# A change to a kernel

A Trainium2 kernel in Tile. Each change is traced through the code before it is run; then its result is given, and at the end why.

## The inputs

From the reference program:

~~~python
D_MODEL = 2048
BATCH = 1
SEQ = 256
DEPTH = 1
HEAD_DIM = 128
N_HEADS_TOTAL = D_MODEL // HEAD_DIM
N_HEADS_MOBA = N_HEADS_TOTAL // 2
N_HEADS_SB = N_HEADS_TOTAL - N_HEADS_MOBA
W_MOBA = N_HEADS_MOBA * HEAD_DIM
W_SB = N_HEADS_SB * HEAD_DIM
D_MIX = W_MOBA + W_SB
D_FF = -(-8 * D_MODEL // (3 * 256)) * 256
MOBA_BLOCK = 256
MOBA_TOPK = 3
MOBA_Q_CHUNK = 32
SB_Q_BLOCK = 128
ROPE_THETA = 500000.0
ROT_DIM = HEAD_DIM // 4
RMS_EPS = 1e-6
FFN_RES_SCALE = 0.5
kernel_name = "hybrid_moba_stickbreaking_macaron_block"
_drawn_inputs = setup_inputs
def setup_inputs(seed: int = 0) -> dict:
    key = jax.random.key(seed)
    ks = jax.random.split(key, 20)
    def w(k, shape, fan_in):
        return jax.random.normal(k, shape, jnp.float32) * (fan_in ** -0.5)
    def gain(k, n):
        return 1.0 + 0.02 * jax.random.normal(k, (DEPTH, n), jnp.float32)
    return {
        "x": jax.random.normal(ks[0], (BATCH, SEQ, D_MODEL), jnp.float32),
        "ffn1_pre_g": gain(ks[1], D_MODEL),
        "ffn1_w_gate": w(ks[2], (DEPTH, D_MODEL, D_FF), D_MODEL),
        "ffn1_w_up": w(ks[3], (DEPTH, D_MODEL, D_FF), D_MODEL),
        "ffn1_w_down": w(ks[4], (DEPTH, D_FF, D_MODEL), D_FF),
        "ffn1_post_g": gain(ks[5], D_MODEL),
        "mix_pre_g": gain(ks[6], D_MODEL),
        "w_in": w(ks[7], (DEPTH, D_MODEL, 3 * D_MIX), D_MODEL),
        "moba_out_g": gain(ks[8], W_MOBA),
        "sb_out_g": gain(ks[9], W_SB),
        "w_out": w(ks[10], (DEPTH, D_MIX, D_MODEL), D_MIX),
        "mix_post_g": gain(ks[11], D_MODEL),
        "ffn2_pre_g": gain(ks[12], D_MODEL),
        "ffn2_w_gate": w(ks[13], (DEPTH, D_MODEL, D_FF), D_MODEL),
        "ffn2_w_up": w(ks[14], (DEPTH, D_MODEL, D_FF), D_MODEL),
        "ffn2_w_down": w(ks[15], (DEPTH, D_FF, D_MODEL), D_FF),
        "ffn2_post_g": gain(ks[16], D_MODEL),
    }
def setup_inputs(seed=0):
    import zlib
    import numpy as np
    out = dict(_drawn_inputs(seed))
    spreads = {}
    factors = {'ffn1_pre_g': 3.313,
     'ffn1_post_g': 4.795,
     'mix_pre_g': 2.767,
     'moba_out_g': 24.58,
     'sb_out_g': 23.548,
     'mix_post_g': 11.931,
     'ffn2_pre_g': 20.59,
     'ffn2_post_g': 36.637}
    for name, (base, spread) in spreads.items():
        noise = np.random.default_rng([zlib.crc32(name.encode()), seed]).standard_normal(out[name].shape)
        drawn = base * np.exp(spread * noise) if base else spread * noise
        out[name] = __import__('jax').numpy.asarray(drawn.astype(out[name].dtype))
    for name, factor in factors.items():
        out[name] = (out[name] * factor).astype(out[name].dtype)
    return out
~~~

## The kernel

This version passes the check below. Parts that the changes do not touch are left out, as marked.

~~~python
from collections import deque
from contextlib import ExitStack
import numpy as np
import concourse.bass as bass
import concourse.tile as tile
from concourse import mybir
from concourse._compat import with_exitstack
F32 = mybir.dt.float32
F32R = mybir.dt.float32r
I32 = mybir.dt.int32
AF = mybir.ActivationFunctionType
ALU = mybir.AluOpType
AX = mybir.AxisListType
P = 128
T = 256
NT = T // P
D = 2048
KD = D // P
FF = 5632
KF = FF // P
HD = 128
NH = 8
CH = 512
NC = D // CH
ROT = 32
THETA = 500000.0
EPS = 1e-6
NEG = -1.0e30
RSQRT0 = float(0x5F3759DF)
SCALE = HD ** -0.5
G_MIXPRE, G_F2PRE, G_MOBA, G_SB, G_END = 0, 16, 32, 40, 48
M_TRI, M_NEGD, M_NEGS, M_COS, M_SIN, M_END = 0, 128, 512, 896, 1152, 1408
def constants():
# ... lines 34 to 43 left out
    ang = (np.arange(T, dtype=np.float32)[:, None] * freq.astype(np.float32)[None, :]).T
    cos, sin = np.cos(ang), np.sin(ang)
    m[:ROT, M_COS:M_COS + T] = np.concatenate([cos, cos])
    m[:ROT, M_SIN:M_SIN + T] = np.concatenate([-sin, sin])
    return c, m
class Weights:
    RAW, PARTS, WIDTH = 3, 3, 1024
    def __init__(self, nc, pool):
        self.nc, self.pool = nc, pool
        self.blocks, self.raw, self.pieces, self.parts = [], {}, [], {}
        self.loaded = self.split = 0
    def add(self, w, k0, nk, c0, cols):
        b = len(self.blocks)
        src = w[k0 * P:(k0 + nk) * P, c0:c0 + cols].rearrange("(k p) f -> p k f", p=P)
        self.blocks.append((src, nk, cols))
        step = self.WIDTH // cols
        ids = []
        for k in range(0, nk, step):
            ids.append(len(self.pieces))
            self.pieces.append((b, k, min(step, nk - k), cols))
        return ids
    def load_to(self, i):
        while self.loaded <= min(i, len(self.blocks) - 1):
            src, nk, cols = self.blocks[self.loaded]
            t = self.pool.tile([P, nk, cols], F32, tag="raw", name=f"raw{self.loaded}", bufs=self.RAW)
# ... lines 69 to 86 stand in the diff
        return self.parts.pop(i)
@with_exitstack
def hybrid_layer(ctx: ExitStack, tc: tile.TileContext, a):
    nc = tc.nc
    const = ctx.enter_context(tc.tile_pool(name="const", bufs=1))
    big = ctx.enter_context(tc.tile_pool(name="big", bufs=1))
    wpool = ctx.enter_context(tc.tile_pool(name="wpool", bufs=2))
    tmp = ctx.enter_context(tc.tile_pool(name="tmp", bufs=2))
    psum = ctx.enter_context(tc.tile_pool(name="psum", bufs=8, space=bass.MemoryType.PSUM))
    def bank(name):
        return psum.tile([P, 512], F32, tag="ps", name=name)
    W = Weights(nc, wpool)
    todo = deque()
    def step(n=1):
        for _ in range(min(n, len(todo))):
            todo.popleft()()
    plan = {}
    def plan_ffn(n):
        wg, wu, wd = (a[f"ffn{n}_w_{x}"] for x in ("gate", "up", "down"))
        for fp in range(KF // 2):
            c0 = fp * 2 * P
            if fp == 0:
                plan["gu", n, fp] = []
                for c in range(4):
                    for j, w in ((0, wg), (1, wu)):
                        plan["gu", n, fp] += [(j, 4 * c, i) for i in W.add(w, 4 * c, 4, c0, 2 * P)]
            else:
                plan["gu", n, fp] = [
                    (j, 8 * b + 4 * s, i) for j, w in ((0, wg), (1, wu)) for b in range(2)
                    for s, i in enumerate(W.add(w, 8 * b, 8, c0, 2 * P))
                ]
        for half in range(2):
            plan["down", n, half] = [i for b in range(KF // 2) for i in W.add(wd, 2 * b, 2, half * 1024, 1024)]
    def plan_mix():
        for g in (1, 0):
            b0 = g * 3 * NH
            for half in range(2):
                plan["v", g, half] = [
                    (4 * b + 2 * s, i) for b in range(4)
                    for s, i in enumerate(W.add(a["w_in"], 4 * b, 4, (b0 + 2 * NH) * P + half * 512, 512))
                ]
            for hp in range(NH // 2):
                for j in range(2):
                    c0 = (b0 + j * NH + 2 * hp) * P
# ... lines 131 to 139 stand in the diff
    nc.scalar.preload_act_table(AF.Silu)
    ident = const.tile([P, P], F32, name="ident")
    graw1 = tmp.tile([KD, P], F32, tag="acc", name="graw1")
    graw = tmp.tile([G_END, P], F32, tag="acc", name="graw")
    xn = const.tile([P, NT, D], F32, name="xn")
    xv = a["x"].rearrange("(t p) d -> p t d", p=P)
    def load_x(c, t):
        nc.sync.dma_start(xn[:, t, c * CH:(c + 1) * CH], xv[:, t, c * CH:(c + 1) * CH])
    load_x(0, 0)
    nc.scalar.dma_start(ident, a["ident"])
    nc.scalar.dma_start(graw1, a["ffn1_pre_g"].rearrange("o (k p) -> (o k) p", p=P))
    W.load_to(0)
    load_x(0, 1)
    W.load_to(1)
    load_x(1, 0)
    load_x(1, 1)
    W.load_to(2)
    for c in (2, 3):
        for t in range(NT):
            load_x(c, t)
    for off, name in ((G_MIXPRE, "mix_pre_g"), (G_F2PRE, "ffn2_pre_g"), (G_MOBA, "moba_out_g"), (G_SB, "sb_out_g")):
        g = a[name].rearrange("o (k p) -> (o k) p", p=P)
        nc.gpsimd.dma_start(graw[off:off + g.shape[0], :], g)
    G1 = const.tile([P, KD], F32, name="G1")
    G = const.tile([P, G_END], F32, name="G")
    ones = const.tile([P, P], F32, name="ones")
    nc.vector.memset(ones, 1.0)
    def turn_gains(dst, src, n):
# ... lines 168 to 179 stand in the diff
        order.enter_context(tc.manual_schedule(engines={nc.tensor.engine, nc.vector.engine, nc.scalar.engine, nc.gpsimd.engine}))
    def run_all(steps):
        for f in steps:
            f()
    def weave(xs, ys):
        for m in range(max(len(xs), len(ys))):
            run_all(xs[m:m + 1])
            run_all(ys[m:m + 1])
    def rsqrt(v, s):
        h, u, y = (s[:, j:j + 1] for j in range(3))
        more = [
            lambda: nc.vector.tensor_scalar(u, y, y, h, op0=ALU.mult, op1=ALU.mult),
            lambda: nc.vector.scalar_tensor_tensor(y, u, 1.5, y, op0=ALU.add, op1=ALU.mult),
        ]
        return y, [
            lambda: nc.vector.tensor_scalar(y.bitcast(I32), v.bitcast(I32), -0.5, RSQRT0, op0=ALU.mult, op1=ALU.add),
# ... lines 196 to 203 stand in the diff
            nc.scalar.activation(d, src, AF.Square, accum_out=self.ss[:, t, c:c + 1])
        def rstd(self, t):
            s = tmp.tile([P, 6], F32, tag="st", name=f"rs_{self.name}{t}", bufs=6)
            tot, base, v = (s[:, j:j + 1] for j in (3, 4, 5))
# ... lines 208 to 216 stand in the diff
            self.name, self.n = name, 0
            self.acc = tmp.tile([P, T], F32, tag="acc", name=f"acc_{name}")
        def add(self, src):
            if self.n == 0:
                nc.scalar.activation(self.acc, src, AF.Square)
            else:
                sq = tmp.tile([P, T], F32, tag="right", name="sqf")
                nc.scalar.activation(sq, src, AF.Square)
                nc.gpsimd.tensor_add(self.acc, self.acc, sq)
            self.n += 1
        def rstd(self, n):
            ps = bank(f"ss_{self.name}")
            z = []
            for t in range(NT):
                nc.tensor.matmul(ps[:, t:t + 1], self.acc[:, t * P:(t + 1) * P], ones[:, 0:1], start=True, stop=True)
            steps = []
            for t in range(NT):
                s = tmp.tile([P, 6], F32, tag="st", name=f"rs_{self.name}{t}", bufs=6)
                nc.vector.tensor_scalar(s[:, 4:5], ps[:, t:t + 1], 1.0 / n, EPS, op0=ALU.mult, op1=ALU.add)
                y, more = rsqrt(s[:, 4:5], s)
                z.append(y)
# ... lines 238 to 243 stand in the diff
            lambda: nc.vector.scalar_tensor_tensor(
                dst[:, 1, :], src, gain, dst[:, 0, :].bitcast(F32), op0=ALU.mult, op1=ALU.subtract),
        )
    class Pre:
        def __init__(self, tag, gains, name, post=None):
            self.tag = tag
            self.xg = big.tile([P, KD, 2, T], F32R, tag=tag, name=f"xg_{name}")
            self.gains, self.name, self.post = gains, name, post
            self.sq = RowSq(f"pre_{name}")
            self.ready = set()
        def update(self, c, t, eng=None):
# ... lines 255 to 265 stand in the diff
                self.update(c, t)
            his, los = [], []
            for b in range(2):
                ks = range(4 * c + 2 * b, 4 * c + 2 * b + 2)
                ps = bank(f"xt_{self.name}{c}{b}")
                for j, k in enumerate(ks):
                    for h, t in enumerate(ts):
                        nc.tensor.transpose(ps[:, (w * j + h) * P:(w * j + h + 1) * P], xn[:, t, k * P:(k + 1) * P], ident)
                for j, k in enumerate(ks):
                    dst = self.xg[:, k, :, slice(ts[0] * P, (ts[-1] + 1) * P)]
                    hi, lo = split_rows(dst, ps[:, w * j * P:w * (j + 1) * P], self.gains[:, k:k + 1])
                    his.append(hi)
                    los.append(lo)
            return his, los
        def group(self, c, ts=(0, 1)):
            for steps in self.turn(c, ts):
                run_all(steps)
        def squares(self, c):
            for t in range(NT):
                self.sq.add(t, c, xn[:, t, c * CH:(c + 1) * CH])
        def columns(self):
            self.z = []
            for t in range(NT):
                z, before, after = self.sq.rstd(t)
# ... lines 290 to 300 stand in the diff
            k = k0 + j
            x = xs(k)
            for f, p in enumerate(ps):
                wh, wl = (w[:, j, f * P:(f + 1) * P] for w in (hi, lo))
                if only is None:
                    nc.tensor.matmul(p, wh, x, start=k == 0, stop=False)
                else:
                    sl = slice(only * P, (only + 1) * P)
                    p2 = p.rearrange("p (s t) -> p s t", s=2)
# ... lines 310 to 330 stand in the diff
                k, part = parts[m]
                mm_tok(ps[t], part, 0, x_of(k), t, k == 0, k == n - 1)
            end(ps, mm, ids[n - 1])
        else:
# ... lines 335 to 368 stand in the diff
        nc.scalar.copy(t, ps[:, T:])
        s = tmp.tile([P, T], F32, tag=tag, name=tag)
# ... lines 371 to 395 stand in the diff
            big.tile([P, m, 2, T], F32R, tag=tag, name=f"h{tag}{n}") for m, tag in zip((16, 16, 8, 4), tags)
        ]
        h_of = lambda ft: hparts[ft // 16][:, ft % 16] if ft < 40 else hparts[3][:, ft - 40]
        xs = lambda k: pre.xg[:, k]
        def gate(ps, g):
            def run():
                s = join(ps, "g")
                nc.vector.tensor_mul(s, s, pre.R)
                nc.scalar.activation(s, s, AF.Silu)
                g.append(s)
            return run
        def up(ps, g, ft):
            def run():
                u = join(ps, "u")
                nc.vector.tensor_mul(u, u, pre.R)
                nc.vector.tensor_mul(u, u, g[0])
                d = h_of(ft)
                nc.scalar.copy(d[:, 0, :], u)
# ... lines 414 to 445 stand in the diff
            pre.columns()
            todo.append(pre.spread)
        for fp in range(KF // 2):
            ps = [[bank(f"p0{n}_{fp}_{f}") for f in range(2)], None]
            ids = plan["gu", n, fp]
            if (n, fp) == (1, 2):
                turn_gains(G, graw, G_END)
            if fp == 0:
                ps[1] = [bank(f"p1{n}_{fp}_{f}") for f in range(2)]
                first_pair(ps, ids)
            else:
                for j, k0, i in ids:
                    ps[j] = ps[j] or [bank(f"p1{n}_{fp}_{f}") for f in range(2)]
                    mm_feat(ps[j], k0, W.get(i), xs)
                    step()
                    if fp == 1:
                        step()
            for f in range(2):
# ... lines 464 to 480 stand in the diff
    mix = {}
# ... lines 482 to 490 stand in the diff
    tri = mixc[:, M_TRI:M_TRI + P]
    negd = mixc[:, M_NEGD:M_NEGD + 3 * P]
    negs = mixc[:, M_NEGS:M_NEGS + 3 * P]
    cosv = mixc[:ROT, M_COS:M_COS + T]
    sinv = mixc[:ROT, M_SIN:M_SIN + T]
    xs = lambda k: pre.xg[:, k]
    qk = big.tile([P, 2, 2, NH, T], F32, tag="B", name="qk")
    vt = big.tile([P, 2, NT, NH * HD], F32, tag="C", name="vt")
    at = big.tile([P, 5, 3 * P], F32, tag="E", name="at")
    om = None
# ... lines 501 to 533 stand in the diff
                pre.squares(c)
            nc.scalar.preload_act_table_set("natural_log_exp_and_others")
            order.close()
            nc.gpsimd.dma_start(mixc, a["mconsts"])
            pre.columns()
            todo.append(pre.spread)
        for t in range(NT):
            nc.scalar.activation(vt[:, g, t, half * 512:(half + 1) * 512], pv[t], AF.Copy, scale=pre.z[t])
    def put_qk(ps, g, j, h):
        def run():
            s = join(ps, "g")
            q = qk[:, g, j, h, :]
            nc.vector.tensor_mul(q, s, pre.R)
            if g == 0:
                sh = tmp.tile([ROT, T], F32, tag="right", name="sh")
                nc.vector.stream_shuffle(sh, q[:ROT], swap)
                nc.gpsimd.tensor_mul(sh, sh, sinv)
                nc.gpsimd.tensor_mul(q[:ROT], q[:ROT], cosv)
                nc.gpsimd.tensor_add(q[:ROT], q[:ROT], sh)
        return run
    def out_head(g, h, p, ss):
        def run():
            po = bank(f"po{g}{h}")
# ... lines 557 to 563 stand in the diff
        q, k = qk[:, 0, 0, h, :], qk[:, 0, 1, h, :]
        e, p = at[:, h % 2], at[:, 2 + h % 2]
        halves = ((0, slice(0, P)), (1, slice(P, 3 * P)))
        def scores():
            sp = bank(f"sp{h}")
            nc.tensor.matmul(sp[:, :P], q[:, :P], k[:, :P], start=True, stop=True)
            nc.tensor.matmul(sp[:, P:3 * P], q[:, P:], k, start=True, stop=True)
            nc.vector.tensor_add(e, sp[:, :3 * P], negd)
            st = tmp.tile([P, 4, 2], F32, tag="sst", name="sst")
            for t, sl in halves:
                nc.vector.reduce_max(st[:, 0, t:t + 1], e[:, sl], axis=AX.X)
            nc.vector.tensor_scalar_mul(st[:, 1, :], st[:, 0, :], -SCALE)
            for t, sl in halves:
                nc.scalar.activation(e[:, sl], e[:, sl], AF.Exp, bias=st[:, 1, t:t + 1], scale=SCALE, accum_out=st[:, 2, t:t + 1])
            nc.vector.reciprocal(st[:, 3, :], st[:, 2, :])
            for t, sl in halves:
                nc.vector.tensor_scalar_mul(e[:, sl], e[:, sl], st[:, 3, t:t + 1])
        def turn():
            pt = bank(f"pt{h}")
            for j in range(3):
                nc.tensor.transpose(pt[:, j * P:(j + 1) * P], e[:, j * P:(j + 1) * P], ident)
            nc.scalar.copy(p, pt[:, :3 * P])
        return scores, turn, out_head(0, h, p, ss)
    def stick(h, ss):
        q, k = qk[:, 1, 0, h, :], qk[:, 1, 1, h, :]
        z, sp, e = at[:, h % 2], at[:, 2 + h % 2], at[:, 4]
        def logs():
            zp = bank(f"zp{h}")
            nc.tensor.matmul(zp[:, :T], k[:, :P], q, start=True, stop=True)
            nc.tensor.matmul(zp[:, T:3 * P], k[:, P:], q[:, P:], start=True, stop=True)
            nc.vector.scalar_tensor_tensor(z, zp[:, :3 * P], SCALE, negs, op0=ALU.mult, op1=ALU.add)
            nc.scalar.activation(e, z, AF.Abs)
            nc.scalar.activation(e, e, AF.Exp, scale=-1.0)
            nc.scalar.activation(e, e, AF.Ln, bias=1.0)
            nc.vector.scalar_tensor_tensor(sp, z, 0.0, e, op0=ALU.max, op1=ALU.add)
        def weigh():
            ps = bank(f"st{h}")
            nc.tensor.matmul(ps[:, :3 * P], tri, sp, start=True, stop=False)
            nc.tensor.matmul(ps[:, P:T], ones, sp[:, T:], start=False, stop=True)
            nc.vector.tensor_sub(z, z, ps[:, :3 * P])
# ... lines 604 to 616 stand in the diff
                    mm_feat(ps, k0, W.get(i), xs)
                    step(2)
                for f in range(1, -1, -1):
                    todo.appendleft(put_qk(ps[f], g, j, 2 * hp + f))
# ... lines 621 to 652 stand in the diff
        nc.sync.dma_start(ov[:, t, c * CH:(c + 1) * CH], xn[:, t, c * CH:(c + 1) * CH])
    def end_f2(post, take):
        def end(ps, mm, last):
            ordered()
            for m in range(3):
# ... lines 658 to 664 stand in the diff
            for c, eng in ((0, None), (2, nc.gpsimd), (1, None), (3, nc.gpsimd)):
# ... lines 666 to 672 stand in the diff
        return end
    ffn(2, mix["pre2"], "DACE", "ffn2_post_g", end_f2)
_INS = [
    "x", "ffn1_pre_g", "ffn1_w_gate", "ffn1_w_up", "ffn1_w_down", "ffn1_post_g", "mix_pre_g", "w_in", "moba_out_g",
    "sb_out_g", "w_out", "mix_post_g", "ffn2_pre_g", "ffn2_w_gate", "ffn2_w_up", "ffn2_w_down", "ffn2_post_g",
]
def kernel(**inputs):
    import concourse.bacc as _bacc
    from concourse.bass_utils import run_bass_kernel_spmd as _run
    nc = _bacc.Bacc("TRN2", target_bir_lowering=False, num_devices=1)
    arrays, args = {}, {}
    for name in _INS:
        v = np.ascontiguousarray(inputs[name])
        if v.ndim == 3:
            v = v[0]
        arrays[f"in_{name}_dram"] = v
        args[name] = nc.dram_tensor(f"in_{name}_dram", v.shape, mybir.dt.from_np(v.dtype), kind="ExternalInput").ap()
    for name, c in zip(("ident", "mconsts"), constants()):
        arrays[f"{name}_dram"] = c
        args[name] = nc.dram_tensor(f"{name}_dram", c.shape, F32, kind="ExternalInput").ap()
    args["out"] = nc.dram_tensor("out_dram", (T, D), F32, kind="ExternalOutput").ap()
# ... lines 694 to 696 left out
    return r.results[0]["out_dram"].reshape(1, T, D)
~~~

## The check

Each version is built for the chip and then run in the instruction-level simulator with its race detector on. The run must end, and the outputs must be finite and agree with the reference within bounds. A version can fail by a data race, a semaphore race, a deadlock, NaN or inf, wrong values, a read of memory that it has not written, or a refusal by the build. The simulator fills memory that was never written with NaN and refuses most reads of bytes that still belong to an earlier tile. Tile gives a tile its slot at its first write; tiles of one tag take their slots in the order in which the code first writes them, while other ready work may be reordered; a deadlock over slots is found when the kernel is built.

## Change 1, to the kernel above

~~~diff
--- before.py
+++ after.py
@@ -69,18 +69,22 @@
             self.nc.sync.dma_start(t, src)
             self.raw[self.loaded] = t
             self.loaded += 1
-    def split_to(self, i, low=None):
+    def split_next(self):
+        n = self.split
+        b, k, nk, cols = self.pieces[n]
+        self.load_to(b)
+        raw = self.raw[b][:, k:k + nk, :]
+        hi = self.pool.tile([P, nk, cols], F32R, tag="whi", name=f"whi{n}", bufs=self.PARTS)
+        lo = self.pool.tile([P, nk, cols], F32R, tag="wlo", name=f"wlo{n}", bufs=self.PARTS)
+        self.nc.scalar.copy(hi, raw)
+        self.parts[n] = (hi, lo, nk)
+        self.split += 1
+        def low(eng, k0=0, k1=nk):
+            eng.tensor_sub(lo[:, k0:k1], raw[:, k0:k1], hi[:, k0:k1].bitcast(F32))
+        return low, lambda eng: low(eng, 0, nk // 2), lambda eng: low(eng, nk // 2, nk)
+    def split_to(self, i, eng=None):
         while self.split <= min(i, len(self.pieces) - 1):
-            n = self.split
-            b, k, nk, cols = self.pieces[n]
-            self.load_to(b)
-            raw = self.raw[b][:, k:k + nk, :]
-            hi = self.pool.tile([P, nk, cols], F32R, tag="whi", name=f"whi{n}", bufs=self.PARTS)
-            lo = self.pool.tile([P, nk, cols], F32R, tag="wlo", name=f"wlo{n}", bufs=self.PARTS)
-            self.nc.scalar.copy(hi, raw)
-            (low or self.nc.vector).tensor_sub(lo, raw, hi.bitcast(F32))
-            self.parts[n] = (hi, lo, nk)
-            self.split += 1
+            self.split_next()[0](eng or self.nc.vector)
     def get(self, i, ahead=PARTS - 1):
         self.split_to(i + ahead)
         self.load_to(self.pieces[i][0] + self.RAW - 1)
@@ -131,9 +135,10 @@
                     plan["qk", g, hp, j] = [
                         (8 * b + 4 * s, i) for b in range(2) for s, i in enumerate(W.add(a["w_in"], 8 * b, 8, c0, 2 * P))
                     ]
-        for g in (1, 0):
-            for half in range(2):
-                plan["o", g, half] = [i for b in range(NH // 2) for i in W.add(a["w_out"], g * NH + 2 * b, 2, half * 1024, 1024)]
+        for half in range(2):
+            plan["o", half] = [
+                i for g in (1, 0) for b in range(NH // 2) for i in W.add(a["w_out"], g * NH + 2 * b, 2, half * 1024, 1024)
+            ]
     plan_ffn(1)
     plan_mix()
     plan_ffn(2)
@@ -168,12 +173,10 @@
         gp = bank("gp")
         nc.tensor.transpose(gp[:, :n], src, ident[:n, :n])
         nc.vector.tensor_copy(dst, gp[:, :n])
-    def row_gain(name, factor=1.0):
+    def row_gain(name):
         g = a[name]
         t = const.tile([P, D], F32, tag="rows", name=f"r_{name}")
         nc.gpsimd.dma_start(t, bass.AP(tensor=g.tensor, offset=g.offset, ap=[[0, P], [1, D]]))
-        if factor != 1.0:
-            nc.gpsimd.tensor_scalar_mul(t, t, factor)
         return t
     order = ExitStack()
     def ordered():
@@ -196,8 +199,8 @@
             lambda: nc.vector.tensor_scalar_mul(h, v, -0.5),
         ] + more * 3
     class RowSq:
-        def __init__(self, name):
-            self.name = name
+        def __init__(self, name, half=False):
+            self.name, self.m = name, 4.0 if half else 1.0
             self.ss = tmp.tile([P, NT, NC], F32, tag="ssq", name=f"ssq_{name}")
         def add(self, t, c, src):
             d = tmp.tile([P, CH], F32, tag="sq", name="sqd", bufs=1)
@@ -208,9 +211,9 @@
             y, steps = rsqrt(v, s)
             return y, [
                 lambda: nc.vector.reduce_sum(tot, self.ss[:, t, :NC - 1], axis=AX.X),
-                lambda: nc.vector.tensor_scalar(base, tot, 1.0 / D, EPS, op0=ALU.mult, op1=ALU.add),
+                lambda: nc.vector.tensor_scalar(base, tot, self.m / D, self.m * EPS, op0=ALU.mult, op1=ALU.add),
             ], [
-                lambda: nc.vector.tensor_scalar(v, self.ss[:, t, NC - 1:], 1.0 / D, base, op0=ALU.mult, op1=ALU.add),
+                lambda: nc.vector.tensor_scalar(v, self.ss[:, t, NC - 1:], self.m / D, base, op0=ALU.mult, op1=ALU.add),
             ] + steps
     class FeatSq:
         def __init__(self, name):
@@ -238,6 +241,13 @@
                 steps.append(more)
             weave(*steps)
             return z
+    def along(z, name):
+        pr = bank(f"pr_{name}")
+        for t in range(NT):
+            nc.tensor.matmul(pr[:, t * P:(t + 1) * P], z[t].to_broadcast([P, P]), ident, start=True, stop=True)
+        R = tmp.tile([P, T], F32, tag="R", name=f"R_{name}")
+        nc.vector.tensor_copy(R, pr[:, :T])
+        return R
     def split_rows(dst, src, gain):
         return (
             lambda: nc.scalar.activation(dst[:, 0, :], src, AF.Copy, scale=gain),
@@ -255,11 +265,6 @@
             if self.post and (c, t) not in self.ready:
                 self.post.update(c, t, eng)
                 self.ready.add((c, t))
-        def settle(self):
-            self.post.finish()
-            for c in (2, 3):
-                for t in range(NT):
-                    self.update(c, t, None if c == 2 else nc.gpsimd)
         def turn(self, c, ts=(0, 1)):
             w = len(ts)
             for t in ts:
@@ -290,11 +295,7 @@
                 self.z.append(z)
                 run_all(before + after)
         def spread(self):
-            pr = bank(f"pr_{self.name}")
-            for t in range(NT):
-                nc.tensor.matmul(pr[:, t * P:(t + 1) * P], self.z[t].to_broadcast([P, P]), ident, start=True, stop=True)
-            self.R = tmp.tile([P, T], F32, tag="R", name=f"R_{self.name}")
-            nc.vector.tensor_copy(self.R, pr[:, :T])
+            self.R = along(self.z, self.name)
     def mm_feat(ps, k0, part, xs, only=None):
         hi, lo, nk = part
         for j in range(nk):
@@ -310,21 +311,22 @@
                     nc.tensor.matmul(p2[:, :, sl], wh, x[:, :, sl], start=k == 0 and only == 0, stop=False)
                 if only != 0:
                     nc.tensor.matmul(p[:, :T], wl, x[:, 0, :], start=False, stop=k == KD - 1)
-    def mm_tok(ps, part, j, x, t, first, last):
+    def mm_tok(ps, part, j, x, t, first, last, terms=(0, 1, 2)):
         hi, lo, _ = part
         xh, xl = (x[:, s, t * P:(t + 1) * P] for s in range(2))
         for cs in [[c] for c in range(len(ps))] if last else [range(len(ps))]:
-            for n, (y, w) in enumerate(((xh, hi), (xh, lo), (xl, hi))):
+            for n in terms:
+                y, w = ((xh, hi), (xh, lo), (xl, hi))[n]
                 for c in cs:
                     nc.tensor.matmul(ps[c], y, w[:, j, c * CH:(c + 1) * CH], start=first and n == 0, stop=last and n == 2)
-    def product(name, ids, x_of, done, end=None):
+    def product(name, ids, x_of, done, end=None, busy=1):
         ps = [[bank(f"{name}_{t}{c}") for c in range(2)] for t in range(NT)]
         n = len(ids)
         for k in range(n - 3 if end else n):
             part = W.get(ids[k])
             for t in range(NT):
                 mm_tok(ps[t], part, 0, x_of(k), t, k == 0, k == n - 1)
-            step()
+            step(busy)
         if end:
             parts = [(n - 3 + m, W.get(ids[n - 3 + m], 2 - m)) for m in range(3)]
             def mm(t, m):
@@ -335,34 +337,71 @@
             for t in range(NT):
                 for c in range(2):
                     done(t, c, ps[t][c])
-    def handover(post, take, before, pre_of):
+    def take_over(pre, mm, ids, need):
+        parts = [W.get(ids[m], 2 - m) for m in range(3)]
+        mm(0, parts[0], 0)
+        his, los10 = pre.turn(1, (0,))
+        run_all(his)
+        steps, others = pre.pending
+        weave(steps, others + los10[:need])
+        pre.update(0, 1)
+        pre.update(1, 1, nc.gpsimd)
+        mm(1, parts[1], 0)
+        mm(2, parts[2], 0)
+        pre.post.finish(2)
+        his, los = pre.turn(0, (1,))
+        run_all(his)
+        run_all(los)
+        run_all(los10[need:])
+        mm(0, parts[0], 1)
+        _, low0, low1 = W.split_next()
+        pre.post.finish()
+        low0(nc.vector)
+        low1(nc.gpsimd)
+        his, los = pre.turn(1, (1,))
+        run_all(his)
+        run_all(los)
+        mm(1, parts[1], 1)
+        W.split_next()[0](nc.gpsimd)
+        pre.update(2, 0)
+        pre.update(2, 1)
+        mm(2, parts[2], 1)
+        W.split_to(ids[0] + 5)
+        pre.update(3, 0, nc.gpsimd)
+        pre.update(3, 1, nc.gpsimd)
+    def handover(post, take, make):
         def end(ps, mm, last):
             ordered()
             for m in range(3):
                 mm(0, m)
             take(0, 0, ps[0][0])
             take(0, 1, ps[0][1])
-            run_all(post.column(0))
-            before()
-            pre = pre_of()
+            for steps in post.column(0):
+                run_all(steps)
+            pre = make()
             mm(1, 0)
             pre.update(0, 0)
-            W.split_to(last + 1, nc.gpsimd)
+            post.hold(2, 0, ps[0][0])
+            W.split_next()[0](nc.gpsimd)
+            post.hold(3, 0, ps[0][1])
             pre.update(1, 0)
             mm(1, 1)
-            W.split_to(last + 2, nc.gpsimd)
+            _, low10, low11 = W.split_next()
+            low11(nc.gpsimd)
             mm(1, 2)
-            post.finish(1)
             take(1, 0, ps[1][0])
             his, los = pre.turn(0, (0,))
             run_all(his[:2])
+            before, after = post.column(1)
+            run_all(before)
             run_all(los[:2])
+            low10(nc.vector)
             take(1, 1, ps[1][1])
             run_all(his[2:])
-            weave(post.column(1), los[2:])
-            W.split_to(last + 3, nc.gpsimd)
-            pre.update(0, 1)
-            pre.update(1, 1)
+            _, low0, low1 = W.split_next()
+            low1(nc.gpsimd)
+            weave(after[:4], [lambda: None] * 2 + los[2:])
+            pre.pending = after[4:], [lambda: low0(nc.vector)]
         return end
     def join(ps, tag):
         t = tmp.tile([P, T], F32, tag="right", name="right")
@@ -371,25 +410,38 @@
         nc.vector.tensor_add(s, ps[:, :T], t)
         return s
     class Post:
-        def __init__(self, name, fg):
-            self.fg, self.sq = fg, RowSq(f"post_{name}")
+        def __init__(self, name, fg, half=False):
+            self.fg, self.sq = fg, RowSq(f"post_{name}", half)
             self.z, self.late = {}, []
         def column(self, t):
             self.z[t], before, after = self.sq.rstd(t)
-            return before + after
+            return before, after
         def update(self, c, t, eng=None):
             sl = slice(c * CH, (c + 1) * CH)
             x, f = xn[:, t, sl], self.fg[:, t, sl]
             if eng is None:
                 nc.vector.scalar_tensor_tensor(x, f, self.z[t], x, op0=ALU.mult, op1=ALU.add)
             else:
-                eng.tensor_scalar_mul(f, f, self.z[t])
+                nc.scalar.activation(f, f, AF.Copy, scale=self.z[t])
                 nc.gpsimd.tensor_add(x, x, f)
         def scale(self, c, t, src, rows):
             sl = slice(c * CH, (c + 1) * CH)
             nc.vector.tensor_mul(self.fg[:, t, sl], src, rows[:, sl])
+        def take(self, half, rows):
+            self.rows = rows
+            def done(t, c, ps):
+                self.sq.add(t, 2 * half + c, ps)
+                self.late.append(((2 * half + c, t), lambda: self.scale(2 * half + c, t, ps, rows)))
+                if half == 0:
+                    self.finish()
+            return done
+        def hold(self, c, t, src):
+            sl = slice(c * CH, (c + 1) * CH)
+            f = self.fg[:, t, sl]
+            nc.scalar.copy(f, src)
+            self.late = [x for x in self.late if x[0] != (c, t)] + [((c, t), lambda: nc.vector.tensor_mul(f, f, self.rows[:, sl]))]
         def finish(self, n=4):
-            run_all(self.late[:n])
+            run_all([f for _, f in self.late[:n]])
             self.late = self.late[n:]
     def ffn(n, pre, tags, row_name, end_of):
         hparts = [
@@ -414,32 +466,28 @@
                 nc.vector.tensor_sub(d[:, 1, :], u, d[:, 0, :].bitcast(F32))
             return run
         def first_pair(ps, ids):
-            hold = 3 if pre.post else 1
-            parts = []
-            for m in range(hold):
+            if pre.post:
+                first = 3
+                take_over(pre, lambda m, part, t: mm_feat(ps[ids[m][0]], ids[m][1], part, xs, t), [i for _, _, i in ids], 4)
+            else:
+                first = 1
+                j, k0, i = ids[0]
+                part = W.get(i)
+                mm_feat(ps[j], k0, part, xs, 0)
+                pre.group(0, (1,))
+                mm_feat(ps[j], k0, part, xs, 1)
+                W.split_to(i + 3)
+            sq = list(range(NC))
+            for m in range(first, len(ids)):
                 j, k0, i = ids[m]
-                parts.append(W.get(i, 2 - m))
-                mm_feat(ps[j], k0, parts[m], xs, 0)
-                if hold > 1 and m != 1:
-                    pre.group(1 - m // 2, (m // 2,))
-            if hold > 1:
-                pre.settle()
-            if hold == 1:
-                pre.group(0, (1,))
-            for m in range(hold):
-                j, k0, i = ids[m]
-                mm_feat(ps[j], k0, parts[m], xs, 1)
-                W.split_to(i + 3)
-                if hold > 1 and m == 0:
-                    pre.group(1, (1,))
-            sq = list(range(NC))
-            for m in range(hold, len(ids)):
-                j, k0, i = ids[m]
+                hi, lo, nk = W.get(i)
                 if m in (1, 3, 5):
+                    mm_feat(ps[j], k0, (hi, lo, nk // 2), xs)
                     pre.group((m + 1) // 2)
+                    mm_feat(ps[j], k0 + nk // 2, (hi[:, nk // 2:], lo[:, nk // 2:], nk - nk // 2), xs)
                 else:
                     pre.squares(sq.pop(0))
-                mm_feat(ps[j], k0, W.get(i), xs)
+                    mm_feat(ps[j], k0, (hi, lo, nk), xs)
             for c in sq:
                 pre.squares(c)
             order.close()
@@ -464,17 +512,10 @@
                 g = []
                 todo.append(gate(ps[0][f], g))
                 todo.append(up(ps[1][f], g, 2 * fp + f))
-        rows = row_gain(row_name, 0.5)
-        post = Post(f"f{n}", big.tile([P, NT, D], F32, tag=pre.tag, name=f"fg{n}"))
-        def take(half):
-            def done(t, c, ps):
-                post.sq.add(t, 2 * half + c, ps)
-                post.late.append(lambda: post.scale(2 * half + c, t, ps, rows))
-                if half == 0:
-                    post.finish()
-            return done
-        product(f"pd{n}0", plan["down", n, 0], h_of, take(0))
-        product(f"pd{n}1", plan["down", n, 1], h_of, None, end_of(post, take(1)))
+        rows = row_gain(row_name)
+        post = Post(f"f{n}", big.tile([P, NT, D], F32, tag=pre.tag, name=f"fg{n}"), half=True)
+        product(f"pd{n}0", plan["down", n, 0], h_of, post.take(0, rows))
+        product(f"pd{n}1", plan["down", n, 1], h_of, None, end_of(post, post.take(1, rows)))
     pre1 = Pre("D", G1, "f1")
     turn_gains(G1, graw1, KD)
     pre1.group(0, (0,))
@@ -482,9 +523,10 @@
     def next_pre(key, *args):
         def make():
             mix[key] = Pre(*args)
+            return mix[key]
         return make
     def end_f1(post, take):
-        return handover(post, take, next_pre("pre", "A", G[:, G_MIXPRE:G_MIXPRE + KD], "mix", post), lambda: mix["pre"])
+        return handover(post, take, next_pre("pre", "A", G[:, G_MIXPRE:G_MIXPRE + KD], "mix", post))
     ffn(1, pre1, "ABCE", "ffn1_post_g", end_f1)
     pre = mix["pre"]
     mixc = const.tile([P, M_END], F32, tag="rows", name="mixc")
@@ -501,33 +543,25 @@
     swap = [(i + ROT // 2) % ROT for i in range(ROT)]
     def project_v(g, half):
         pv = {}
-        def mm(k0, part, ts=(0, 1)):
+        def mm(m, part, ts):
             for t in ts:
                 if t not in pv:
                     pv[t] = bank(f"pv{g}{half}{t}")
-            for j in range(part[2]):
-                k = k0 + j
-                for t in ts:
-                    mm_tok([pv[t]], part, j, pre.xg[:, k], t, k == 0, k == KD - 1)
+                for terms in ((0, 1), (2,)):
+                    for j in range(part[2]):
+                        k = ids[m][0] + j
+                        mm_tok([pv[t]], part, j, pre.xg[:, k], t, k == 0, k == KD - 1, terms)
         ids = plan["v", g, half]
         rest = 0
         if (g, half) == (1, 0):
             rest = 3
-            parts = [W.get(ids[m][1], 2 - m) for m in range(rest)]
-            for m in range(rest):
-                mm(ids[m][0], parts[m], (0,))
-                if m != 1:
-                    pre.group(1 - m // 2, (m // 2,))
-            pre.settle()
-            for m in range(rest):
-                mm(ids[m][0], parts[m], (1,))
-                W.split_to(ids[m][1] + 3)
-                if m == 0:
-                    pre.group(1, (1,))
+            take_over(pre, lambda m, part, t: mm(m, part, (t,)), [i for _, i in ids], 2)
         for m in range(rest, len(ids)):
+            part = W.get(ids[m][1])
+            mm(m, part, (0,))
             if rest and m in (3, 5):
                 pre.group((m + 1) // 2)
-            mm(ids[m][0], W.get(ids[m][1]))
+            mm(m, part, (1,))
             step()
         if rest:
             for c in range(NC):
@@ -557,7 +591,7 @@
             v = vt[:, g, :, h * HD:(h + 1) * HD]
             nc.tensor.matmul(po[:, :T], v[:, 0, :], p[:, :T], start=True, stop=False)
             nc.tensor.matmul(po[:, P:T], v[:, 1, :], p[:, T:], start=False, stop=True)
-            run_all(split_rows(om[:, g * NH + h], po[:, :T], G[:, G_MOBA + g * NH + h:G_MOBA + g * NH + h + 1]))
+            nc.scalar.copy(qk[:, g, 0, h, :], po[:, :T])
             ss.add(po[:, :T])
         return run
     def moba(h, ss):
@@ -604,13 +638,27 @@
             nc.scalar.activation(z, z, AF.Exp)
         return logs, weigh, out_head(1, h, z, ss)
     sums = [FeatSq("a"), FeatSq("b")]
+    def norm(g):
+        z, R = [], []
+        def scale(h):
+            def run():
+                k = g * NH + h
+                t = tmp.tile([P, T], F32, tag="u", name="on")
+                hi, lo = om[:, k, 0], om[:, k, 1]
+                c = G_MOBA + k
+                nc.vector.scalar_tensor_tensor(t, qk[:, g, 0, h, :], G[:, c:c + 1], R[0], op0=ALU.mult, op1=ALU.mult)
+                nc.scalar.copy(hi, t)
+                nc.vector.tensor_sub(lo, t, hi.bitcast(F32))
+            return run
+        return [
+            lambda: z.extend(sums[g].rstd(NH * HD)), lambda: None, lambda: R.append(along(z, f"o{g}")),
+        ] + [scale(h) for h in range(NH)]
     for g, head in ((1, stick), (0, moba)):
         for half in range(2):
             project_v(g, half)
         if om is None:
             om = big.tile([P, 2 * NH, 2, T], F32R, tag="D", name="om")
         for hp in range(NH // 2):
-            new = []
             for j in range(2):
                 ps = [bank(f"pq{g}{hp}{j}{f}") for f in range(2)]
                 for k0, i in plan["qk", g, hp, j]:
@@ -621,32 +669,17 @@
             s0, s1 = head(2 * hp, sums[g]), head(2 * hp + 1, sums[g])
             for x, y in zip(s0, s1):
                 todo.extend((x, y))
+        todo.extend(norm(g))
     post = Post("mix", big.tile([P, NT, D], F32, tag="A", name="fgm"))
-    def take_o(g, half):
-        def done(t, c, ps):
-            cc = 2 * half + c
-            f = post.fg[:, t, cc * CH:(cc + 1) * CH]
-            if g == 1:
-                nc.scalar.activation(f, ps, AF.Copy, scale=zg[t])
-            else:
-                nc.vector.scalar_tensor_tensor(f, ps, zg[t], f, op0=ALU.mult, op1=ALU.add)
-                post.sq.add(t, cc, f)
-                post.late.append(lambda: post.scale(cc, t, f, rows))
-                if half == 0:
-                    post.finish()
-        return done
-    for g in (1, 0):
-        if g == 0:
+    rows = row_gain("mix_post_g")
+    order_o = [g * NH + h for g in (1, 0) for h in range(NH)]
+    def x_o(k):
+        if k == NH:
             step(len(todo))
-            rows = row_gain("mix_post_g")
-        zg = sums[g].rstd(NH * HD)
-        x_of = lambda k: om[:, g * NH + k]
-        product(f"pw{g}0", plan["o", g, 0], x_of, take_o(g, 0))
-        end = None
-        if g == 0:
-            end = handover(
-                post, take_o(0, 1), next_pre("pre2", "B", G[:, G_F2PRE:G_F2PRE + KD], "f2", post), lambda: mix["pre2"])
-        product(f"pw{g}1", plan["o", g, 1], x_of, take_o(g, 1), end)
+        return om[:, order_o[k]]
+    product("pw0", plan["o", 0], x_o, post.take(0, rows), busy=3)
+    product("pw1", plan["o", 1], x_o, None, handover(
+        post, post.take(1, rows), next_pre("pre2", "B", G[:, G_F2PRE:G_F2PRE + KD], "f2", post)))
     ov = a["out"].rearrange("(t p) d -> p t d", p=P)
     def put(post, c, t, eng=None):
         post.update(c, t, eng)
@@ -658,7 +691,8 @@
                 mm(0, m)
             for c in range(2):
                 take(0, c, ps[0][c])
-            run_all(post.column(0))
+            for steps in post.column(0):
+                run_all(steps)
             post.finish()
             for m in range(3):
                 mm(1, m)
@@ -666,7 +700,9 @@
                 put(post, c, 0, eng)
             for c in range(2):
                 take(1, c, ps[1][c])
-            weave(post.column(1), [lambda: None] * 3 + post.late)
+            before, after = post.column(1)
+            run_all(before)
+            weave(after, [lambda: None] * 3 + [f for _, f in post.late])
             for c, eng in ((0, None), (1, nc.gpsimd), (2, None), (3, None)):
                 put(post, c, 1, eng)
             order.close()
~~~

### Trace

1. Hunks in order.
- `Weights`: `split_next` splits one piece and returns the low-half writer whole or in halves (tags `whi`, `wlo`, 3 slots; `raw`, 3 slots).
- `plan_mix`: `w_out` blocks now run half-major, g=1 then g=0.
- `row_gain` loses its factor; `RowSq` gains `m` = 4 or 1.
- `along` makes an `R` tile from a bank; `settle` goes.
- `mm_tok` gains `terms`; `product` gains `busy`.
- `take_over` and `handover` are new bodies; `Post` gains `take` and `hold`, and the eng update uses ScalarE.
- `first_pair` and `project_v` are reordered.
- `out_head` writes `qk`; `norm` writes `om`.
- The output projection is one 16-term product, and `rows` is made before it. `end_f2` adapts to the new pairs and tuples.

2. Half factor. `base` uses `m/D` and `m*EPS`, and `v` uses `m/D`. With m=4 the result is rsqrt(4(ms+eps)), which equals 0.5/rms. FFN posts pass `half=True` and mix does not, so the values match the old 0.5 on the rows.

3. Piece order. Handover starts with `W.split == last+1`, because the end parts used `get(ids[n-3+m], 2-m)`. The first `split_next` follows `mm(1, 0)`, the second follows `mm(1, 1)` and the third follows `mm(1, 2)`, so each finds the slot its predecessor's last read frees. In `take_over`, pieces last+4 and last+5 follow `mm(0, parts[0], 1)` and `mm(1, parts[1], 1)`, and `split_to(ids[0] + 5)` = last+6 follows the third. There are three slots and never four live pieces.

4. Is some low half read unwritten? last+1 is written whole on GpSimd. last+2 gets `low11` then `low10`. last+3 gets `low1`, and its `low0` travels in `pre.pending`, run by `weave(steps, others + los10[:need])` before `mm(2, parts[2], 0)`. `mm(0)` and `mm(1)` use only the first two. nk is 2 for v and 4 for gate/up, so the halves cover all rows.

5. Raw slots. For the first gate/up pair (fp = 0), blocks hold one piece each. `get(ids[1])` loads block b+4 over b+1 and `get(ids[2])` loads b+5 over b+2. The reads of both are already emitted. b+6 over b+3 comes with `split_to(ids[0]+5)`, after the pending `low0`. For v, two pieces share a block: b+4 replaces b+1, fully read, while b+2, still pending, is replaced only by b+5 later.

6. Hand trip of `take_over` for v, need=2. m=0 has k=0,1, m=1 has k=2,3 and m=2 has k=4,5. Chunk 0, t=0 was turned in handover, lows included. `los10[:2]` are k=4,5, enough for m=2; the rest run before m=3. For FFN2, m=2 has k=4..7 and need=4. Both suffice.

7. Accumulation flags. `terms` (0,1) over j then (2,) gives start only at k=0, n=0 and stop only at k=15, n=2, each bank holding one group. For `mm_feat`, `only=0` runs for three pieces and then `only=1`; the t=1 columns find clear bits and overwrite. The `wl` product over both halves is delayed to `only=1`, when both are turned. Splitting nk=4 as 2+2 uses `k0 + nk // 2` and sliced `hi`, `lo`, so the k values match.

8. `late` list. After t=0: [(2,0),(3,0)]. `hold(2,0)` gives [(3,0),(2,0)h] and `hold(3,0)` gives [(2,0)h,(3,0)h]. t=1 adds (2,1),(3,1). `finish(2)` scales the held pair and `finish()` scales the PSUM pair, both ahead of `update(2,*)` and `update(3,*)`. `column` returns lists of 2 and 9; handover runs 4 of the 9 and leaves 5 pending, finished before `pre.update(0, 1)`. In `end_f2` the tuples are unpacked.

9. Banks at the FFN2 takeover, where PE order is manual: t=1 product banks 2, `ps[0]` 2, xt10 2, `ps[1]` 2, so 8 once xt00 is freed by `los[2:]`, already emitted. `turn(0,(1,))` needs xt10 free. Its lows are in the weave, and they wait on ScalarE's earlier `his`. `finish()` then frees two for `turn(1,(1,))`. No cycle appears.

10. Does `nc.scalar.copy(qk[:, g, 0, h, :], po[:, :T])` destroy a live q? Besides `put_qk`, only `scores` or `logs` of the same head read it, earlier in `todo`. Other heads use other slices. Pre2 (tag B) is first written in the last handover, after `norm`'s reads.

11. Is `om` ready for k=0..7, which is `om[:, 8..15]`? norm(1) adds 11 items behind at most about ten. The two g=0 `project_v` calls step 8 each, and the first hp pair steps 16 more, so it drains long before the product. For k=8, `x_o` runs `step(len(todo))` before returning `om[:, 0]`. The weight row order (8..15, 0..7) equals `order_o`.

12. `R` slots, two: R_o1 takes R_f1's, and R_o0 has no later reader to wait for: R_o1's readers come in norm(1), and R_mix's last, the last `put_qk`, was pushed to the left of norm(0). `st` has six slots: pre.z of mix keeps its two until V is scaled. `along` yields z[n] on all partitions, right for feature-major data.

13. `rows = row_gain("mix_post_g")` now precedes pending `todo` work. Tag `rows` has one slot, still held by `mixc`, which the last `put_qk` (`sinv`, `cosv`) and `scores` (`negd`) read later in the code. Does the DMA overwrite or deadlock? The slot is granted at the first write, and `mixc` is released only after all its accessors, later ones included. So the DMA is unready while those readers are ready. `order.close()` ran in the first `project_v`, so no manual order pins GpSimd here. Do those readers need `rows`? They need PSUM: pw0 holds 4 banks, leaving 4 for transient sp, pt, po, ss and pr, none waiting on the gain. `rows` is first needed in `take` after k=15. No cycle is visible.

14. Engine legality: GpSimd ops touch SBUF only (`low`, `tensor_add`). `hold` and `out_head` read PSUM on ScalarE. `scale=self.z[t]` is a [P,1] operand. The two SBUF inputs in `norm` both start at partition 0. Tile space does not grow.

15. Weighing: nothing certain was found. The riskiest new access is the early write of the `rows` slot in step 13, closed by release after all readers and by `order.close()` leaving the queue free to reorder. A slot deadlock at build is the residual danger. The forecast is a pass.

Verdict before the run: it passes the check (chance of passing: 79 in 100).

### Result

The version passed the check.

## Why change 1 passed

A near version read memory that it had not written, or went out of bounds:

~~~text
RuntimeError: Attempt to read data for sbuf tensor xg_f2_9596 (id: 1359) accessed memory that's potentially conflicting with
  - qk_6230 (line 540, id: 894)
~~~

From that version to this one (the hunks that bear on the fault; 5 others are left out):

~~~diff
--- before.py
+++ after.py
@@ -403,5 +401,6 @@
             _, low0, low1 = W.split_next()
             low1(nc.gpsimd)
-            pre.pending = after, [lambda: None] * 2 + los[2:] + [lambda: low0(nc.vector)]
+            weave(after[:4], [lambda: None] * 2 + los[2:])
+            pre.pending = after[4:], [lambda: low0(nc.vector)]
         return end
     def join(ps, tag):
~~~

The easiest place to break is the first product in `take_over`, where `mm(0, parts[0], 0)` precedes `weave(steps, others + los10[:need])`. In FFN2 that product is `mm_feat` on a piece with `nk` = 4. It reads both halves, `x[:, :, sl]`, of `xg` for k = 0 to 3, token tile 0. `handover` writes the low halves of k = 0 and 1 with `run_all(los[:2])`. The low halves of k = 2 and 3 come from `weave(after[:4], [lambda: None] * 2 + los[2:])`, still inside `handover` and so ahead of the product.

The near version put `los[2:]` into `pre.pending`, so they were written only after `mm(0, parts[0], 0)`. Its message names `xg_f2` and `qk`. Both use tag "B", so the unwritten bytes still belonged to `qk`. The message does not name the instruction; the k = 2, 3 low-half read in that first product is the likely one. The mix takeover escapes in both versions, because its first piece covers only k = 0 and 1 and its second product follows the weave.

The deciding rules are the checker's refusal to read an earlier tile's bytes, from the message and the stated check, and the code's own write order. `low0` may stay pending, since it fills the third piece, first read by `mm(2, parts[2], 0)`.

On a chip. No chip run of this version is shown, and a pass in the simulator leaves that open.

The trace in hindsight. The forecast was right. Step 6 decided it: "Chunk 0, t=0 was turned in handover, lows included" is true and covers the near fault, but it quotes no line and does not set the order of the `los[2:]` weave against the first FFN2 product, which reads k = 0 to 3. Step 1 is false in "The output projection is one 16-term product": there are two calls, `pw0` and `pw1`, with 16 terms each. The other counts recompute: lists of 2 and 9 with 5 left pending, 8 banks, 11 items in `norm`. The pass settles step 13's doubt for the build and the simulator: the early `rows` DMA causes no slot deadlock. Step 15 ranked that access above the nearer danger in `handover`.

To carry over. When operand-writing steps are deferred across a handover, list the indices that the first consumer reads for each caller's piece size, and check that every half of them is written earlier in the code.
